# Two-layer modulated transformer with mLSTM, gated linear attention and latent attention

A Trainium2 kernel in Tile, and a series of changes to it. Each change is traced through the code, then its result is given.

For each layer, `mixer` computes an mLSTM branch, a gated linear attention (GLA) branch and a latent attention branch over five 128-token tiles, and `tail_half` applies the output mix, the norms and a gated feed-forward in three chunks. Many matmul operands are split by `hsplit` or `wsplit` into a high and a low F32R part, and `mm3` sums three products in PSUM. ScalarE does most copies and the table functions, VectorE and GpSimd most of the arithmetic, and the DMAs are issued from SP. Generators such as `ada` and `b_tiles` are advanced in between, so that modulation weights stream while other work runs. Tile orders reads and writes of each tile and hands out the slots of each tag.

## The inputs

The reference program's inputs, by name, type and shape:

~~~text
x_prompt: float32 [1, 128, 1024]
x_sample: float32 [1, 512, 1024]
state_mlstm_C: float32 [1, 2, 2, 4, 32, 64]
state_mlstm_n: float32 [1, 2, 2, 4, 32]
state_mlstm_m: float32 [1, 2, 2, 4]
state_gla_S: float32 [1, 2, 2, 4, 32, 64]
cache_mla_ckv: float32 [1, 2, 128, 128]
cache_mla_krope: float32 [1, 2, 128, 32]
c: float32 [1, 1024]
c_ctx: float32 [1024]
w_ada: float32 [2, 1024, 6144]
b_ada: float32 [2, 6144]
w_in: float32 [2, 1024, 2000]
m_gate_b: float32 [2, 16]
m_norm_g: float32 [2, 256]
g_w2: float32 [2, 2, 16, 128]
g_b2: float32 [2, 2, 128]
g_norm_g: float32 [2, 256]
a_q_norm_g: float32 [2, 256]
a_kv_norm_g: float32 [2, 128]
a_w_uq: float32 [2, 256, 768]
a_w_ukv: float32 [2, 128, 1024]
w_out: float32 [2, 1024, 1024]
ln1_g: float32 [2, 1024]
ln1_b: float32 [2, 1024]
w_ffn_gate: float32 [2, 1024, 2816]
w_ffn_up: float32 [2, 1024, 2816]
w_ffn_down: float32 [2, 2816, 1024]
ln2_g: float32 [2, 1024]
ln2_b: float32 [2, 1024]
~~~

## The kernel

This version passes the check below. Parts that the changes do not touch are left out, as marked.

~~~python
import numpy as np
import concourse.bass as bass
import concourse.tile as tile
from concourse import mybir
F32 = mybir.dt.float32
F32R = mybir.dt.float32r
AF = mybir.ActivationFunctionType
ALU = mybir.AluOpType
AX = mybir.AxisListType
PSUM = bass.MemoryType.PSUM
DRAM = bass.MemoryType.DRAM
L = 2
D = 1024
NT = 5
FF = 2816
NM = FF // 128
ALPHA = (2 * L) ** 0.25
KSC = 32 ** -0.5
ASC = 96 ** -0.5
CHUNKS = (8, 7, 7)
LEVELS = (64, 32, 16, 8, 4, 2, 1)
NSEG = len(LEVELS) + 2
HALF = 64 * len(LEVELS)
GN = (256, 384)
GO = (0, 256)
EXP_LN_SET = 6
def tcol(t):
    return (0, t * 128) if t < 2 else (1, (t - 2) * 128)
def build(nc, tc, I, O, dbg=None, layers=L, stop=None):
    V, S, P, T = nc.vector, nc.scalar, nc.gpsimd, nc.tensor
    def dma(out, in_):
        return nc.sync.dma_start(out=out, in_=in_)
    def pool(name, bufs=1, **kw):
        return tc.tile_pool(name=name, bufs=bufs, reuse_waits="tile", **kw)
    def act(out, in_, f, **kw):
        return S.activation(out=out, in_=in_, func=f, **kw)
    def tt(out, a, b, op, e=V):
        return e.tensor_tensor(out=out, in0=a, in1=b, op=op)
    def ts(out, a, s1, s2, o0, o1=None, e=V):
        if o1 is None:
            return e.tensor_scalar(out, a, s1, None, op0=o0)
        return e.tensor_scalar(out, a, s1, s2, op0=o0, op1=o1)
    def stt(out, a, s, b, o0, o1, e=V):
        return e.scalar_tensor_tensor(out=out, in0=a, scalar=s, in1=b, op0=o0, op1=o1)
    def mm(out, lhsT, rhs, start=True, stop=True):
        return T.matmul(out, lhsT, rhs, start=start, stop=stop)
    def mm3(out, a, b, start, stop):
        mm(out, a[0], b[0], start, False)
        mm(out, a[0], b[1], False, False)
        mm(out, a[1], b[0], False, stop)
    def show(name, ap):
        if dbg is not None:
            dbg(name, ap)
    def load_set(k):
        return S.add_instruction(mybir.InstLoadActFuncSet(name=nc.get_next_instruction_name(), act_func_set_id=k))
    ADD, SUB, MUL, MAX, MIN = ALU.add, ALU.subtract, ALU.mult, ALU.max, ALU.min
# ... lines 57 to 60 left out
    dram = top.enter_context(tc.tile_pool(name="dram", bufs=1, space=DRAM))
    hp = top.enter_context(pool("hp"))
    psl = top.enter_context(tc.tile_pool(name="psl", bufs=1, space=PSUM, reuse_waits="tile"))
    where, ring, turn = {"a": (psl, 2, 1)}, {}, {}
    def psum(name, **tags):
        st = ExitStack()
        p = st.enter_context(tc.tile_pool(name=name, bufs=1, space=PSUM, reuse_waits="tile", side="right"))
        for t, (n, w) in tags.items():
            where[t] = (p, n, w)
            ring[t] = t
        return st
    def pt(t, name):
        turn[t] = turn.get(t, -1) + 1
        u = ring[t][turn[t] % len(ring[t])]
        p, n, w = where[u]
        return p.tile([128, 512] if w == 1 else [128, w, 512], F32, tag=u, bufs=n, name=name)
    def pa(name="pa"):
        return pt("a", name)
    def pb(name="pb"):
        return pt("b", name)
    def pq(name="pq"):
        return pt("q", name)
    RAW, SPL, TAIL = 4, 3, 2
    def raw(name="raw"):
        return wp.tile([128, 1024], F32, tag="raw", bufs=RAW, name=name)
    def wsplit(src, n=1024, own=None, e=V):
        r = raw()
        dma(r[:, :n] if len(src.shape) == 2 else
            r[:, :n].rearrange("p (a b) -> p a b", a=src.shape[1]), src)
        p, tag, bufs = own or (wp, "w", SPL)
        h = p.tile([128, 1024], F32R, tag=tag + "h", bufs=bufs, name="wh")
        l = p.tile([128, 1024], F32R, tag=tag + "l", bufs=bufs, name="wl")
        act(h[:, :n], r[:, :n], AF.Copy)
        tt(l[:, :n], r[:, :n], h[:, :n].bitcast(F32), SUB, e=e)
        return h, l
    ident = cst.tile([128, 128], F32, name="ident")
    dma(ident, I["c_ident"])
    ones = cst.tile([128, 1], F32, name="ones")
    V.memset(ones, 1.0)
    maskT = cst.tile([128, 2, 128], F32, name="maskT")
    lvm = cst.tile([128, 6, 32], F32, name="lvm")
    expd = cst.tile([64, 2, 128], F32, name="expd")
    wseg = cst.tile([128, 2, NSEG * 128], F32R, name="wseg")
# ... lines 104 to 114 left out
    cT = cst.tile([128, 8, 2], F32, name="cT")
    dma(cT, I["cT"])
    scT = cst.tile([128, 8, 32], F32, name="scT")
# ... lines 118 to 120 left out
    grow = dram.tile([L, 2, 2, 1024], F32, name="grow")
    xsp = dram.tile([NT, 128, 1024], F32, name="xsp")
    modT = {}
    behind = {}
    arp = {}
    def araw(name):
        return arp[0].tile([128, 512], F32, tag="araw", bufs=3, name=name)
    def ada(l, grp):
        if l not in modT:
            modT[l] = cst.tile([128, 4, 8, 2], F32, name=f"modT{l}")
        mt = modT[l]
        acc = pt("c", "ada")
        for k in range(8):
            r = arp[0].tile([128, 2048], F32, tag="araw4", bufs=1, name="araw")
            dma(r, I["w_ada"][l, k * 128:(k + 1) * 128, grp * 2048:(grp + 1) * 2048])
            for j in range(4):
                mm(acc[32 * j:32 * j + 32, :], scT[:, k, :], r[:, 512 * j:512 * j + 512], k == 0, k == 7)
            if k < 7:
                yield
        rows = arp[0].tile([128, 512], F32, tag="adar", bufs=1, name="adar")
        for j in range(4):
            dma(rows[32 * j:32 * j + 32, :],
                I["b_ada"][l:l + 1, grp * 2048 + j * 512: grp * 2048 + (j + 1) * 512].to_broadcast([32, 512]))
        tt(rows, acc, rows, ADD)
        tr = pt("c", "adaT")
        for b in range(4):
            T.transpose(tr[:, b * 128:(b + 1) * 128], rows[:, b * 128:(b + 1) * 128], ident)
        trv = tr.rearrange("p (b j c) -> p b j c", b=4, j=4)
        parts = {0: ((0, 0), (1, 2)), 1: ((2, 2),), 2: ((3, 0),)}[grp]
        for part, j0 in parts:
            V.tensor_copy(mt[:, part].rearrange("p (j b) c -> p b j c", j=2), trv[:, :, j0:j0 + 2, 0:2])
        if grp:
            j0 = 0 if grp == 1 else 2
            for j in range(2):
                dma(grow[l, grp - 1, :, j * 512:(j + 1) * 512], rows[32 * (j0 + j):32 * (j0 + j) + 2, :])
        yield
    sel = cst.tile([128, 2, 32], F32, name="sel")
    V.memset(sel, 0.0)
    for c in range(2):
        V.memset(sel[:, c, c:c + 1], 1.0)
    def ada_lanes(l, part):
        if l not in modT:
            modT[l] = cst.tile([128, 4, 8, 2], F32, name=f"modT{l}")
        for hf in range(2):
            cols = slice(part * 1024 + hf * 512, part * 1024 + hf * 512 + 512)
            A = [arp[0].tile([128, 512], F32, tag=f"aacc{c}", bufs=1, name="aacc") for c in range(2)]
            for k in range(8):
# ... lines 168 to 174 left out
                else:
                    stt(A[0], r, scT[:, k, 0:1], A[0], MUL, ADD)
                    pr_ = arp[0].tile([128, 512], F32, tag="aprod", bufs=2, name="aprod")
# ... lines 178 to 180 left out
            rows = arp[0].tile([128, 128], F32, tag="arows", bufs=2, name="arows")
# ... lines 182 to 198 left out
    def affine(l, which, ln):
        mt = modT[l]
        A = cst.tile([128, 8, 2], F32, tag="affA", bufs=2, name="affA")
        B = cst.tile([128, 8, 2], F32, tag="affB", bufs=2, name="affB")
# ... lines 203 to 206 left out
        else:
            g = cst.tile([128, 2, 8], F32, tag="lnfm", bufs=2, name="lnfm")
# ... lines 209 to 215 left out
    feat = [(hp.tile([128, 8, GN[g]], F32R, name=f"h{g}"), hp.tile([128, 8, GN[g]], F32R, name=f"l{g}")) for g in range(2)]
    def hT_tiles():
        return feat
    def to_hT(z, t, AB, hT, tmp_pool):
        g, o = tcol(t)
        c = 0 if t == 0 else 1
        A, B = AB
        for hf in range(2):
# ... lines 224 to 227 left out
            tmp = tmp_pool.tile([128, 4, 128], F32, tag="hTtmp", bufs=2, name="hTtmp")
# ... lines 229 to 238 left out
    def rstd_small(out, a, tp, eps, n):
        pr = a.shape[0]
        ae = tp.tile([128, n], F32, tag=f"rs_a{n}", bufs=2, name="rs_a")[:pr]
        y = tp.tile([128, n], F32, tag=f"rs_y{n}", bufs=2, name="rs_y")[:pr]
        t1 = tp.tile([128, n], F32, tag=f"rs_t{n}", bufs=2, name="rs_t")[:pr]
        if n == 1:
            ts(ae, a, eps, -0.5, ADD, MUL)
            act(y, ae, AF.Ln, scale=-2.0)
            act(y, y, AF.Exp, scale=-0.5)
            stt(t1, y, ae, y, MUL, MUL)
            stt(out, t1, 1.5, y, ADD, MUL)
            return
        ts(ae, a, eps, None, ADD)
        act(y, ae, AF.Ln)
        act(y, y, AF.Exp, scale=-0.5)
        tt(t1, y, y, MUL)
        stt(t1, t1, -0.5, ae, MUL, MUL)
        stt(out, t1, 1.5, y, ADD, MUL)
    def hsplit(h, l, src, e=V):
        act(h, src, AF.Copy)
        tt(l, src, h.bitcast(F32), SUB, e=e)
    def first_units(l):
        return [(I["w_inM"][l], 112), (I["w_inA"][l, 3], 128), (I["w_inA"][l, 4], 128)]
    def mixer(l, hT, adas, pm0, ws=None):
# ... lines 263 to 266 left out
        misc = pr.tile([112, 640], F32, name="misc")
# ... lines 268 to 274 left out
        qg = g0.tile([128, 640], F32, name="qg")
        kg = g0.tile([128, 640], F32, name="kg")
        gn = g0.tile([128, 512], F32, name="gn")
        dma(gn, I["gn"][l:l + 1, :].to_broadcast([128, 512]))
        b2 = g0.tile([128, 256], F32, name="b2")
        dma(b2, I["g_b2"][l:l + 1, :].to_broadcast([128, 256]))
        gw2 = g0.tile([96, 256], F32, name="gw2")
        dma(gw2[64:96, :], I["g_w2"][l])
        def weave(n):
            for _ in range(n):
                next(adas, None)
# ... lines 286 to 296 left out
        def b_tiles(q, evac, wv=0):
            ws = []
            for u in range(2):
                weave(wv)
                ws.append(wsplit(I["w_inB"][l, q, u]))
            for t in range(NT):
                g, o = tcol(t)
                h, lo = hT[g]
                acc = pa("accB")
                for k in range(8):
                    wh, wl = ws[k // 4]
                    c = slice((k % 4) * 256, (k % 4) * 256 + 256)
                    mm3(acc[:, :256], (h[:, k, o:o + 128], lo[:, k, o:o + 128]), (wh[:, c], wl[:, c]), k == 0, k == 7)
                evac(acc[:, :256], t)
                yield
        def b_quarter(q, evac, wv=0):
            for _ in b_tiles(q, evac, wv):
                pass
        m1 = ExitStack()
        mp = m1.enter_context(pool(f"ml{l}"))
        qm = mp.tile([128, 640], F32, name="qm")
        km = mp.tile([128, 640], F32, name="km")
        v1 = mp.tile([128, NT, 4, 65], F32, name="v1")
# ... lines 320 to 338 left out
        R = [64, NT, 128]
        def row(name):
            return mp.tile(R, F32, name=name)
        F_, I_ = row("rowF"), row("rowI")
        P.memset(F_, 0.0)
        P.memset(I_, 0.0)
        gb = mp.tile([64, 2], F32, name="gbias")
# ... lines 346 to 350 left out
        bc = mp.tile([64, 2, NT, 128], F32, name="rowBC")
# ... lines 352 to 356 left out
        rmask = mp.tile([64, 2, 640], F32, name="rmask")
        dma(rmask, I["c_reset"])
        fw, bw = (slice(0, 32), slice(None)), (slice(32, 64), slice(None, None, -1))
        def scan(out, d0, d1, init, o0, o1):
            for i in (fw, bw):
                V.tensor_tensor_scan(out[i], d0[i], d1[i], init, op0=o0, op1=o1)
# ... lines 363 to 365 left out
        BU = mp.tile([64, 2, NT], F32, name="BU")
# ... lines 367 to 369 left out
        mi = mp.tile([64, 2, NT], F32, name="mi")
        mo = mp.tile([64, NT], F32, name="mo")
# ... lines 372 to 377 left out
        dc = mp.tile([64, NT], F32, name="dc")
        tt(dc, mi[:, 1], mi[:, 0], ADD)
        act(dc, dc, AF.Exp)
        mt_ = mp.tile([64, 2, NT], F32, name="mt_")
# ... lines 382 to 384 left out
        for d in range(2):
            dma(O["m"][l, d], mo[32 * d:32 * d + 4, 0:1])
        mib = mt_[:, 0].unsqueeze(2).to_broadcast(R)
        dlb = mt_[:, 1].unsqueeze(2).to_broadcast(R)
        M_ = row("rowM")
        tt(M_, bc[:, 1], mib, MAX)
        it_ = rmask[:, 0].rearrange("p (a b) -> p a b", a=NT)
        tt(it_, mib, M_, SUB)
        act(it_, it_, AF.Exp)
        tt(bc[:, 0], bc[:, 0], M_, ADD)
        eg = rmask[:, 1].rearrange("p (a b) -> p a b", a=NT)
        act(eg, bc[:, 0], AF.Exp, scale=-1.0)
        tt(e_, I_, dlb, ADD)
        act(e_, e_, AF.Exp)
        tok = mp.tile([128, 3, NT, 2, 4], F32, name="tok")
        for i, (src, sc) in enumerate(((I_, -1.0), (e_, KSC), (eg, 1.0))):
            tr = pb("tokT")
            for t in range(NT):
                T.transpose(tr[:, t * 64:(t + 1) * 64], src[:, t], ident[:64, :64])
            act(tok[:, i], tr[:, :NT * 64].rearrange("p (t d r) -> p t d r", t=NT, d=2)[:, :, :, 0:4], AF.Copy, scale=sc)
        dce = mp.tile([128, 2, NT], F32, name="dce")
        dps = pb("dps")
# ... lines 407 to 409 left out
        qi = mp.tile([128, 2, 512], F32, name="qi")
# ... lines 411 to 414 left out
        CS = {}
        for d in range(2):
            for j in range(1, 5):
                CS[d, j] = mp.tile([128, 4, 65], F32, name=f"C{d}{j}")
                dma(CS[d, j], I["cinit"][l, d].rearrange("p (h v) -> p h v", h=4))
        kt_ = mp.tile([128, NT, 128], F32, name="kt_")
        for t in range(NT):
            tr = pb("kT")
            T.transpose(tr[:, :128], km[:, t * 128:(t + 1) * 128], ident)
            act(kt_[:, t], tr[:, :128], AF.Copy)
        def pos2tile(d, j):
            return 0 if j == 0 else (j if d == 0 else 5 - j)
        Cout = mp.tile([128, 2, 65], F32, name="Cout")
        Cc = {}
        for d in range(2):
            Cc[d] = mp.tile([128, 65], F32, tag=f"Cc{d}", bufs=2, name="Cc")
            dma(Cc[d], I["ccinit"][l, d])
        for j in range(0, 4):
            for d in range(2):
                t = pos2tile(d, j)
                kw = mp.tile([128, 4, 32], F32, tag="kw", bufs=2, name="kw")
                tt(kw, kt_[:, t].rearrange("p (h d) -> p h d", h=4),
                   tok[:, 1, t, d].unsqueeze(2).to_broadcast([128, 4, 32]), MUL)
                U = pb("U")
                for h in range(4):
                    mm(U[32 * h:32 * h + 32, 0:65], kw[:, h], v1[:, t, h])
                if j == 0:
                    V.tensor_copy(Cout[:, d], U[:, 0:65])
                else:
                    c_ = mp.tile([128, 65], F32, tag=f"Cc{d}", bufs=2, name="Cc")
                    stt(c_, Cc[d], dce[:, d, j:j + 1], U[:, 0:65], MUL, ADD)
                    Cc[d] = c_
                    for h in range(4):
                        r = slice(32 * h, 32 * h + 32)
                        act(CS[d, j + 1][r, h], c_[r], AF.Copy)
                if j == 0:
                    dma(O["C"][l, d].rearrange("h d v -> (h d) v"), Cout[:, d, 0:64])
                    dma(O["n"][l, d].rearrange("h d -> (h d)").unsqueeze(1), Cout[:, d, 64:65])
        mouts = {}
        ssq = pp.tile([128, 2, NT, 4], F32, name="ssq")
        for t in range(NT):
            c = slice(t * 128, (t + 1) * 128)
            hr = mp.tile([128, 2, 4, 65], F32, tag="hr", bufs=2, name="hr")
# ... lines 458 to 463 left out
            for d in range(2):
                Mb = Mbs[d]
                Dt = mp.tile([128, 4, 128], F32, tag="Dt", bufs=3, name="Dt")
# ... lines 467 to 487 left out
            dn = mp.tile([128, 2, 4, 1], F32, tag="dn", bufs=2, name="dn")
# ... lines 489 to 491 left out
            hs = mp.tile([128, 4, 64], F32, tag="hs", bufs=2, name="hs")
            tt(hr[:, :, :, 0:64], hr[:, :, :, 0:64], dn.to_broadcast([128, 2, 4, 64]), MUL)
            tt(hs, hr[:, 0, :, 0:64], hr[:, 1, :, 0:64], ADD)
            mean = mp.tile([128, 4], F32, tag="mean", bufs=2, name="mean")
            V.tensor_reduce(mean, hs, AX.X, ADD)
            ts(mean, mean, -1.0 / 64, None, MUL)
            hc = mouts[t] = pp.tile([128, 4, 64], F32, tag="hc", bufs=NT, name="hc")
# ... lines 499 to 501 left out
        ms_ = mp.tile([128, NT * 4], F32, name="ms_")
        ts(ms_, ssq[:, 0].rearrange("p a b -> p (a b)"), 1.0 / 64, None, MUL)
        mrs = mp.tile([128, NT, 4], F32, name="mrs")
# ... lines 505 to 508 left out
        gv = g0.tile([128, NT, 256], F32, name="gv")
        qh = [pp.tile([128, 2, 128], F32, name=f"qh{t}") for t in range(NT)]
        kh = [pp.tile([128, 2, 128], F32, name=f"kh{t}") for t in range(NT)]
        zball = g0.tile([128, NT, 256], F32, name="zb")
        zb = [zball[:, t] for t in range(NT)]
        totd = g0.tile([128, NT, 2], F32, name="totd")
        ORD = (0, 1, 4, 2, 3)
        def evs(dst, sc=1.0):
            return lambda a, c: act(dst[:, c], a, AF.Copy, scale=sc)
        def gla_gates(t, n):
# ... lines 519 to 521 left out
            ze = g0.tile([128, 2, 256], F32, tag="ze", bufs=1, name="ze")[:, 0:n]
# ... lines 523 to 528 left out
        def lg_split(t):
            lg = [g0.tile([128, 256], F32R, tag=n, bufs=1, name=n) for n in ("lgh", "lgl")]
            hsplit(lg[0], lg[1], zb[t])
            return lg
        def ep_mm(out, lg, d, c0, n):
            w = wseg[:, d, c0:c0 + n]
            mm(out, lg[0][:, d * 128:(d + 1) * 128], w, True, False)
            mm(out, lg[1][:, d * 128:(d + 1) * 128], w, False, True)
        def gla_ends(t):
# ... lines 538 to 543 left out
            kx = g0.tile([128, 2, 128], F32, tag="kx", bufs=2, name="kx")
# ... lines 545 to 551 left out
        def gla_keys(t, kx):
            tr = pa("khT")
            for d in range(2):
                T.transpose(tr[:, d * 128:(d + 1) * 128], kx[:, d], ident)
            act(kh[t], tr[:, :256].rearrange("p (d x) -> p d x", d=2), AF.Copy)
        gate, mixs = {}, {}
        acq = [pp.tile([128, 640], F32, name=f"acq{i}") for i in range(2)]
        akv = pp.tile([128, 640], F32, name="akv")
        def evg(q):
            def f(acc, t):
                e = gate[q, t]
                if q:
                    raw_ = gp.tile([128, 256], F32, tag="graw", bufs=2, name="graw")
                    V.tensor_copy(raw_, acc)
                    acc = raw_
                act(e, acc, AF.Exp, scale=-1.0)
                act(e, e, AF.Ln, bias=1.0)
                act(e, e, AF.Exp, scale=-1.0)
                tt(e, e, gn[:, q * 256:(q + 1) * 256], MUL, e=P)
                if q:
                    tt(e, e, raw_, MUL, e=P)
                else:
                    tt(mouts[t], mouts[t], e.rearrange("p (h v) -> p h v", h=4), MUL, e=P)
            return f
# ... lines 576 to 586 left out
        agn = pp.tile([128, 3], F32, name="agn")
# ... lines 588 to 590 left out
        def evlat(i):
            def f(a, c):
                act(srcs[i][:, c], a, AF.Copy)
            return f
        ra_ = pp.tile([128, 15], F32, name="ra_")
        def sums_lat(i):
            sq = pp.tile([128, 640], F32, tag="sq2", bufs=1, name="sq2")
            act(sq, srcs[i], AF.Square)
            ssp = pa("ssp")
            for t in range(NT):
                mm(ssp[:, t:t + 1], sq[:, t * 128:(t + 1) * 128], ones[:, 0:1])
            ts(ra_[:, 5 * i:5 * i + 5], ssp[:, 0:5], (1.0 / 256, 1.0 / 256, 1.0 / 128)[i], None, MUL)
# ... lines 603 to 606 left out
        g1 = ExitStack()
        gp = g1.enter_context(pool(f"gla{l}"))
        for t in range(NT):
            gate[0, t] = gp.tile([128, 256], F32, tag="gate", bufs=NT, name="gate")
            gate[1, t] = kh[t].rearrange("p a b -> p (a b)")
        Stt = {}
        for d in range(2):
            for j in range(1, 5):
                Stt[d, j] = gp.tile([128, 256], F32, name=f"S{d}{j}")
                dma(Stt[d, j], I["sinit"][l, d])
        Sout = gp.tile([128, 2, 64], F32, name="Sout")
        Sc = {}
        for d in range(2):
            Sc[d] = gp.tile([128, 64], F32, tag=f"Sc{d}", bufs=1, name="Sc")
            dma(Sc[d], I["scinit"][l, d])
        sums_lat(2)
        q2 = b_tiles(2, evg(0), wv=3)
        for j in range(0, 4):
            next(q2)
            for d in range(2):
                t = pos2tile(d, j)
                U = pa("U2")
                for h in range(4):
                    mm(U[32 * h:32 * h + 32, 0:64], kh[t][:, d, 32 * h:32 * h + 32], gv[:, t, 64 * h:64 * h + 64])
                if j == 0:
                    V.tensor_copy(Sout[:, d], U[:, 0:64])
                    dma(O["S"][l, d].rearrange("h d v -> (h d) v"), Sout[:, d])
                else:
                    stt(Sc[d], Sc[d], totd[:, t, d:d + 1], U[:, 0:64], MUL, ADD)
                    for h in range(4):
                        r, v = slice(32 * h, 32 * h + 32), slice(64 * h, 64 * h + 64)
                        act(Stt[d, j + 1][r, v], Sc[d][r], AF.Copy)
        tt(ra_[:, 5:10], ra_[:, 5:10], ra_[:, 0:5], ADD)
        rr = gp.tile([128, 10], F32, name="rr")
        rstd_small(rr, ra_[:, 5:15], gp, 1e-6, 10)
        weave(100)
        ads.close()
        g2 = ExitStack()
        gi = g2.enter_context(pool(f"glat{l}"))
        Xqe = [gi.tile([128, 4, 8, 128], F32, name=f"Xqe{j}") for j in range(2)]
        for x_ in Xqe:
            P.memset(x_, 0.0)
        def gla_levels(t):
            c = slice(t * 128, (t + 1) * 128)
            lg = lg_split(t)
            E = {}
            for n, dirs in (("EK", (0, 1)), ("EQ", (1, 0))):
                E[n] = gi.tile([128, 7, 2, 64], F32, tag=n, bufs=1, name=n)
# ... lines 655 to 658 left out
            Xk = gi.tile([128, 7, 128], F32, tag="Xk", bufs=2, name="Xk")
            Xq = gi.tile([128, 8, 128], F32, tag="Xq", bufs=1, name="Xq")
            for i, hw in enumerate(LEVELS):
                def v(a):
                    return a.rearrange("p (n s h) -> p s n h", s=2, h=hw)
                def e(a):
                    return a[:, i].rearrange("p s (n h) -> p s n h", h=hw)
# ... lines 666 to 673 left out
        def gla_scores(t, Xk, xe):
            A = gi.tile([128, 4, 128], F32, tag="At", bufs=2, name="At")
            lw_, lv = pb("lw"), pq("lv").rearrange("p a b -> p (a b)")
            for b in range(4):
                o = slice(32 * b, 32 * b + 32)
                ob = slice(32 * (b ^ 1), 32 * (b ^ 1) + 32)
                mm(lw_[o, 256:384], Xk[:, 1, o], xe[:, :, 1, ob])
            for i in range(2, 8):
                for b in range(4):
                    o = slice(32 * b, 32 * b + 32)
                    k_ = Xk[:, i, o] if i < 7 else kg[:, t * 128 + 32 * b:t * 128 + 32 * b + 32]
                    mm(lv[o, 128 * (i - 2):128 * (i - 1)], k_, xe[:, :, i, o])
            f, s_ = slice(0, 64), slice(64, 128)
            mm(lw_[f, 0:256], Xk[:, 0, f], xe[:, :, 0, s_])
            mm(lw_[s_, 0:256], Xk[:, 0, s_], xe[:, :, 0, f])
            am = gi.tile([128, 6, 4, 32], F32, tag="am", bufs=1, name="am")
            tt(am, lv[:, 0:768].rearrange("p (i h c) -> p i h c", i=6, h=4),
               lvm.unsqueeze(2).to_broadcast([128, 6, 4, 32]), MUL)
            tt(am[:, 0:3], am[:, 0:3], am[:, 3:6], ADD)
            tt(am[:, 0], am[:, 0], am[:, 1], ADD)
            w0 = lw_[:, 0:256].rearrange("p (h c) -> p h c", h=4)
            w1 = lw_[:, 256:384].rearrange("p (h c) -> p h c", h=4)
            act(A[f, :, s_], w0[f], AF.Copy)
            act(A[s_, :, f], w0[s_], AF.Copy)
            for b in range(4):
                o = slice(32 * b, 32 * b + 32)
                ob = slice(32 * (b ^ 1), 32 * (b ^ 1) + 32)
                act(A[o, :, ob], w1[o], AF.Copy)
                tt(A[o, :, o], am[o, 0], am[o, 2], ADD)
            return A
        def gla_rows(t, A):
            o = pb("go")
            if t:
                for d in range(2):
                    j = t if d == 0 else 5 - t
                    mm(o[:, :256], qh[t][:, d], Stt[d, j], d == 0, False)
            for h in range(4):
                mm(o[:, 64 * h:64 * h + 64], A[:, h], gv[:, t, 64 * h:64 * h + 64], not t, not t or h == 3)
            go = qh[t].rearrange("p d (a v) -> p (d a) v", a=2)
            V.tensor_copy(go, o[:, :256].rearrange("p (h v) -> p h v", h=4))
            sqr = g0.tile([128, 2, 256], F32, tag="ze", bufs=1, name="sqr")[:, 0].rearrange("p (h v) -> p h v", h=4)
            act(sqr, go, AF.Square)
            V.tensor_reduce(ssq[:, 1, t], sqr, AX.X, ADD)
        def scale_latents(j):
            for t0, n in ((0, 4), (4, 1)):
                R_ = pa("Rb")
                for i in range(n):
                    T.transpose(R_[:, i * 128:(i + 1) * 128],
                                rr[:, 5 * j + t0 + i:5 * j + 1 + t0 + i].to_broadcast([128, 128]), ident)
                c = slice(t0 * 128, (t0 + n) * 128)
                for i in ((0, 1), (2,))[j]:
                    stt(srcs[i][:, c], srcs[i][:, c], agn[:, i:i + 1], R_[:, :n * 128], MUL, MUL)
        def q_acc(m, g, acc):
            c = slice(GO[g], GO[g] + GN[g])
            w = slice(m * 128, (m + 1) * 128)
            for k in range(2):
                mm3(acc[:, :GN[g]], (wuq[k][0][:, w], wuq[k][1][:, w]), (hT[g][0][:, 6 + k], hT[g][1][:, 6 + k]), k == 0, k == 1)
            return acc[:, :GN[g]], c
        def rope_part(m, dst):
            for g in range(2):
                ac_, c = q_acc(m, g, pa("racc"))
                act(dst[:, c], ac_, AF.Copy)
# ... lines 736 to 738 left out
        X = {0: gla_levels(0)}
        scale_latents(0)
        for t in range(NT):
# ... lines 742 to 748 left out
            gla_rows(t, gla_scores(t, *X[t]))
            if t == 1:
                scale_latents(1)
            if t == 3:
                wuq = [wsplit(I["w_uq"][l, k]) for k in range(2)]
                wkv = wsplit(I["w_ukv"][l])
                for i in range(2):
                    for g in range(2):
                        hsplit(hT[g][0][:, 6 + i], hT[g][1][:, 6 + i], acq[i][:, GO[g]:GO[g] + GN[g]])
                rope_part(4, acq[0])
                rope_part(6, acq[1])
        a4 = gp.tile([128, NT * 4], F32, name="a4")
        ts(a4, ssq[:, 1].rearrange("p a b -> p (a b)"), 1.0 / 64, None, MUL)
        rs4 = pp.tile([128, NT, 4], F32, name="rs4")
        rstd_small(rs4.rearrange("p a b -> p (a b)"), a4, gp, 1e-6, NT * 4)
        rss = [rs4[:, t] for t in range(NT)]
        g2.close()
        lat2 = ExitStack()
        qp = lat2.enter_context(pool(f"qa{l}", side="right"))
        ckv = (qp.tile([128, 768], F32R, name="ckvh"), qp.tile([128, 768], F32R, name="ckvl"))
        krs = [qp.tile([32, 768], F32R, name=f"krs{j}") for j in range(2)]
        tr = pa("ckT")
        T.transpose(tr[:, 0:128], akv[:, 0:128], ident)
        T.transpose(tr[:, 128:160], misc[0:32, 0:128], ident[0:32, 0:32])
        cko = qp.tile([128, 160], F32, name="cko")
        V.tensor_copy(cko, tr[:, 0:160])
        dma(O["ckv"][l], cko[:, 0:128])
        dma(O["kr"][l], cko[:, 128:160])
        nc_ = qp.tile([128, 128], F32, name="nc_")
        dma(nc_, I["ckvT"][l])
        for dst, src in ((slice(0, 128), akv[:, 0:128]), (slice(128, 256), nc_), (slice(256, 768), akv[:, 128:640])):
            hsplit(ckv[0][:, dst], ckv[1][:, dst], src)
        kc = nc_[0:32]
        dma(kc, I["krT"][l])
        cs = [pp.tile([128, 640], F32, tag="sq2", bufs=1, name="cs")[:, 0:512], akv[:, 0:512]]
# ... lines 784 to 789 left out
        for c, src in ((slice(0, 128), misc[0:32, 0:128]), (slice(128, 256), kc), (slice(256, 768), kr)):
            hsplit(krs[0][:, c], krs[1][:, c], src)
        g1.close()
        g0s.close()
        pm.close()
        pm = psum(f"ps_a{l}", q=(2, 2), b=(2, 1))
        qp = lat2.enter_context(pool(f"qb{l}", side="right"))
        qr = [[qp.tile([128, 640], F32R, name=f"qr{r}{i}") for i in range(2)] for r in range(2)]
        Kt = [[qp.tile([96, 768], F32R, name=f"K{i}{j}") for j in range(2)] for i in range(3)]
        sums = qp.tile([128, NT, 8], F32, name="sums")
        Vt = qp.tile([128, 6, 512], F32, name="Vt")
# ... lines 801 to 803 left out
        def rope(r):
            a, b = acq
            if r:
                rope_part(4 + r, a)
                yield
                rope_part(6 + r, b)
            tt(a[:, 128:640], a[:, 128:640], cs[0], MUL)
            tt(b[:, 128:640], b[:, 128:640], cs[1], MUL)
            tt(a[:, 128:640], a[:, 128:640], b[:, 128:640], ADD)
            hsplit(qr[r][0], qr[r][1], a)
            yield
        def vals():
            for kt in range(6):
                acc = pa("vacc")
                c = slice(kt * 128, (kt + 1) * 128)
                mm3(acc, (ckv[0][:, c], ckv[1][:, c]), (wkv[0][:, 512:1024], wkv[1][:, 512:1024]), True, True)
                act(Vt[:, kt], acc, AF.Copy)
                yield
        from itertools import chain
# ... lines 823 to 846 left out
        def proj(p, one=None):
            for hh in range(2):
                Qs[2 * p + hh] = [qp.tile([96, 640], F32R, tag=f"Q{j}", bufs=3, name="Qh") for j in range(2)]
# ... lines 850 to 854 left out
            def k_acc(cc, acc):
                c = slice(cc * 384, (cc + 1) * 384)
                mm3(acc[:, :384], (wkv[0][:, w], wkv[1][:, w]), (ckv[0][:, c], ckv[1][:, c]), True, True)
                return acc[:, :384], c
            def q_out(acc, c):
                for hh in range(2):
                    q = Qs[2 * p + hh]
                    hsplit(q[0][0:64, c], q[1][0:64, c], acc[64 * hh:64 * hh + 64])
            def k_out(acc, c):
                for hh in range(2):
                    k = Kt[(2 * p + hh) % 3]
                    hsplit(k[0][0:64, c], k[1][0:64, c], acc[64 * hh:64 * hh + 64])
# ... lines 867 to 879 left out
        def scores(h):
            q, k = Qs[h], Kt[h % 3]
            for t in range(1, NT):
                sp = pq("sp")
                for cc in range(2):
                    tc_, kc = slice(t * 128, (t + 1) * 128), slice(128 + cc * 320, 448 + cc * 320)
                    mm3(sp[:, cc, 0:320], (q[0][:, tc_], q[1][:, tc_]), (k[0][:, kc], k[1][:, kc]), True, True)
                nm = qp.tile([128, 1], F32, tag="nm", bufs=4, name="nm")
                V.tensor_reduce(nm, sp[:, :, 0:320], AX.XY, MAX, negate=True)
                Pt = (ap if h % 2 else qp).tile([128, 640], F32, tag="Pt", bufs=5, name="Pt")
                act(Pt.rearrange("p (a b) -> p a b", a=2), sp[:, :, 0:320], AF.Exp, bias=nm,
                    accum_out=sums[:, t, h:h + 1])
                rc = qp.tile([128, 1], F32, tag="rc", bufs=4, name="rc")
                V.reciprocal(rc, sums[:, t, h:h + 1])
                tt(Pt, Pt, rc.to_broadcast([128, 640]), MUL, e=P) if t % 4 else ts(Pt, Pt, rc, None, MUL)
                Ps[h, t] = Pt
        def prompt_scores(p):
            sp = pb("spp")
            for hh in range(2):
                h = 2 * p + hh
                q, k = Qs[h], Kt[h % 3]
                mm3(sp[:, hh * 128:(hh + 1) * 128], (q[0][:, 0:128], q[1][:, 0:128]), (k[0][:, 0:128], k[1][:, 0:128]),
                    True, True)
            nm = ap.tile([128, 2], F32, tag="nm2", bufs=2, name="nm2")
            V.tensor_reduce(nm, sp[:, 0:256].rearrange("p (a b) -> p a b", a=2), AX.X, MAX, negate=True)
            Pp[p] = ap.tile([128, 256], F32, tag="Pp", bufs=1, name="Pp")
            for hh in range(2):
                act(Pp[p][:, hh * 128:(hh + 1) * 128], sp[:, hh * 128:(hh + 1) * 128], AF.Exp, bias=nm[:, hh:hh + 1],
                    accum_out=sums[:, 0, 2 * p + hh:2 * p + hh + 1])
            rc = ap.tile([128, 2], F32, tag="rc2", bufs=2, name="rc2")
            V.reciprocal(rc, sums[:, 0, 2 * p:2 * p + 2])
            pv = Pp[p].rearrange("p (a b) -> p a b", a=2)
            tt(pv, pv, rc.unsqueeze(2).to_broadcast([128, 2, 128]), MUL, e=P)
        def ptile(h, kt):
            tr = pb("PT")
            for t in range(1, NT):
                T.transpose(tr[:, (t - 1) * 128:t * 128], Ps[h, t][:, kt * 128:(kt + 1) * 128], ident)
            PT = ap.tile([128, 512], F32, tag="PT", bufs=8, name="PT")
            if kt % 2:
                V.tensor_copy(PT, tr)
            else:
                act(PT, tr, AF.Copy)
            return PT
        def values(p, PA):
            O_ = pt("o", "O")
            PTp = ap.tile([128, 256], F32, tag="PTp", bufs=1, name="PTp")
            def out(c, src):
                for g in range(2):
                    lo, hi = max(c.start, GO[g]), min(c.stop, GO[g] + GN[g])
                    if lo < hi:
                        d = slice(lo - GO[g], hi - GO[g])
                        hsplit(mixT[g][0][:, 4 + p, d], mixT[g][1][:, 4 + p, d], src[:, lo - c.start:hi - c.start])
            def prompt_T():
                tr = pb("PTp")
                for hh in range(2):
                    T.transpose(tr[:, hh * 128:(hh + 1) * 128], Pp[p][:, hh * 128:(hh + 1) * 128], ident)
                V.tensor_copy(PTp, tr[:, 0:256])
            Op = pb("Op")
            def prompt_O():
                for hh in range(2):
                    h = 2 * p + hh
                    mm(Op[64 * hh:64 * hh + 64, 0:128], Vt[:, 0, h * 64:(h + 1) * 64], PTp[:, hh * 128:(hh + 1) * 128])
            PB = {}
            for kt in range(NT):
                PB[kt] = ptile(2 * p + 1, kt)
                if kt == 0:
                    prompt_T()
                if kt not in (1, 4):
                    continue
                ins = None
                ks = (1, 0) if kt == 1 else (4, 3, 2)
                for k in ks:
                    for hh in (1, 0):
                        h = 2 * p + hh
                        with tc.issue_after(ins.ins) if ins else nullcontext():
                            i_ = mm(O_[64 * hh:64 * hh + 64, :], Vt[:, 1 + k, h * 64:(h + 1) * 64], (PA[k], PB[k])[hh],
                                    k == 1, k == 2)
                        ins = ins or i_
                if kt == 1:
                    with tc.issue_after(ins.ins):
                        prompt_O()
            out(slice(0, 128), Op[:, 0:128])
            out(slice(128, 640), O_)
# ... lines 963 to 970 left out
        for p in range(4):
            scores(2 * p + 1)
            prompt_scores(p)
            PA = [ptile(2 * p, kt) for kt in range(NT)]
# ... lines 975 to 1009 left out
    def norm_rows(fp, x, t, st):
        mv = fp.tile([128, 2], F32, tag="mv", bufs=2, name="mv")
        V.bn_aggr(mv, st)
        rs = fp.tile([128, 1], F32, tag="lrs", bufs=2, name="lrs")
        rstd_small(rs, mv[:, 1:2], fp, 1e-5, 1)
        nb = fp.tile([128, 1], F32, tag="lnb", bufs=2, name="lnb")
        stt(nb, mv[:, 0:1], -1.0, rs, MUL, MUL)
        act(x, x, AF.Identity, scale=rs, bias=nb)
    def tail_half(l, mixT, xsrc, adas):
# ... lines 1019 to 1022 left out
        x = [fp.tile([128, 1024], F32, name=f"x{t}") for t in range(NT)]
# ... lines 1024 to 1026 left out
        def gates(n):
            gt = fp.tile([128, 2, 1024], F32, tag="grow", bufs=1, name="grow")
            for c in range(2):
                dma(gt[:, c], grow[l, n, c:c + 1].to_broadcast([128, 1024]))
            return gt
        def norm_weights(n):
            lw = fp.tile([128, 2, 1024], F32, name="lrow")
            for c in range(2):
                dma(lw[:, c], I["ln_rows"][l, 2 * n + c:2 * n + c + 1].to_broadcast([128, 1024]))
            return lw
        def evac_to_x(gt, hf, first, stats):
            def f(acc, t):
                c = slice(hf * 512, hf * 512 + 512)
                tmp = fp.tile([128, 512], F32, tag="etmp", bufs=2, name="etmp")
# ... lines 1041 to 1051 left out
        st = [fp.tile([128, 2, 6], F32, tag="st", bufs=NT, name="st") for t in range(NT)]
        def rows_out(t):
            o = O["yp"] if t == 0 else O["ys"][(t - 1) * 128:t * 128, :]
            for a in range(2):
                c = slice(512 * a, 512 * a + 512)
                tt(x[t][:, c], x[t][:, c], lw[:, 0, c], MUL, e=V if t > 2 else P)
                tt(x[t][:, c], x[t][:, c], lw[:, 1, c], ADD, e=V if t > 3 else P)
                dma(o[:, c], x[t][:, c])
        def norm_out(t):
            o = O["yp"] if t == 0 else O["ys"][(t - 1) * 128:t * 128, :]
            mv = fp.tile([128, 2], F32, tag="mv", bufs=2, name="mv")
            V.bn_aggr(mv, st[t])
            rs = fp.tile([128, 1], F32, tag="lrs", bufs=2, name="lrs")
# ... lines 1065 to 1071 left out
        def lhs_mix(k, t):
            g, o = tcol(t)
            return mixT[g][0][:, k, o:o + 128], mixT[g][1][:, k, o:o + 128]
        AB = affine(l, 1, (l, 0))
        hh = hT_tiles()
        def then(f, g):
            def h(acc, t):
                f(acc, t)
                return g(t)
            return h
        def after_mix(t):
            norm_rows(fp, x[t], t, st[t])
            return to_hT(x[t], t, AB, hh, fp)
# ... lines 1085 to 1088 left out
        st = [fp.tile([128, 2, 6], F32, tag="st", bufs=NT, name="st") for t in range(NT)]
        m0 = 0
        for ci, nm_ in enumerate(CHUNKS):
            gT = {}
            def gu(acc, w, g):
                for k in range(8):
                    c = slice(k * 128, (k + 1) * 128)
                    mm3(acc[:, :GN[g]], (w[0][:, c], w[1][:, c]), (hh[g][0][:, k], hh[g][1][:, k]), k == 0, k == 7)
            def gate_up(ms, first):
                ws, sgs = {}, {}
                for m in ms:
                    gT[m] = tuple(fp.tile([128, 640], F32R, tag=n, bufs=max(CHUNKS) + 1, name=n) for n in ("gh", "gl"))
                def w_of(m, n):
                    return wsplit(I["w_" + n][l, m], own=own if first and m == ms[0] else None, e=P if first else V)
# ... lines 1103 to 1121 left out
            def gate_(m, g, ws, sgs):
                pg = pa("pg")
                gu(pg, ws[m][0], g)
                sg = sgs[m, g] = fp.tile([128, 384], F32, tag="sg", bufs=4, name="sg")
                act(sg[:, :GN[g]], pg[:, :GN[g]], AF.Silu)
            def up_(m, g, ws, sgs):
                n = GN[g]
                pu = pa("pu")
                gu(pu, ws[m][1], g)
                sg, (gh, gl) = sgs[m, g], gT[m]
                behind[0] = tt(sg[:, :n], sg[:, :n], pu[:, :n], MUL)
                behind[1] = act(gh[:, GO[g]:GO[g] + n], sg[:, :n], AF.Copy)
                tt(gl[:, GO[g]:GO[g] + n], sg[:, :n], gh[:, GO[g]:GO[g] + n].bitcast(F32), SUB)
            m = m0
            while m < m0 + nm_:
# ... lines 1137 to 1139 left out
                if first:
                    lw0 = [fp.tile([128, 1024], F32, tag="tw" + a, bufs=2, name="lw0") for a in "hl"]
# ... lines 1142 to 1149 left out
            def lhs_g(k, t):
                return gT[m0 + k][0][:, t * 128:(t + 1) * 128], gT[m0 + k][1][:, t * 128:(t + 1) * 128]
            last = ci == len(CHUNKS) - 1
            if last:
                tc.keep_in_program_order(load_set(EXP_LN_SET))
                if l + 1 < layers:
                    for _ in adas:
                        pass
                    AB = affine(l + 1, 0, (l, 1))
# ... lines 1159 to 1184 left out
    def xin(t):
        return I["xp"] if t == 0 else I["xs"][(t - 1) * 128:t * 128, :]
# ... lines 1187 to 1191 left out
    xT = p0.tile([128, 8, 640], F32, name="xT")
    for t in range(NT):
        r = p0.tile([128, 1024], F32, tag="xrow", bufs=NT, name="xrow")
# ... lines 1195 to 1202 left out
    A0 = p0.tile([128, 8, 2], F32, name="A0")
    B0 = p0.tile([128, 8, 2], F32, name="B0")
    NQ, KQ, W = 4, 2, 256
    ada_ = pq("ada")
    WQ = (1,2)
    fu = []
    for src, M in first_units(0):
        fu.append((raw(), *(wp.tile([128, 1024], F32R, tag="w" + x, bufs=SPL, name="w" + x) for x in "hl"), src, M))
    for qt in range(NQ):
        acc = ada_[:, 0, (qt * W) % 512:(qt * W) % 512 + W]
        bias = p0.tile([64, W], F32, tag="adab", bufs=2, name="adab")
# ... lines 1214 to 1216 left out
        for k in range(8):
            r = p0.tile([128, 2, W], F32, tag="araw0", bufs=16, name="araw0")
# ... lines 1219 to 1228 left out
        rows = p0.tile([64, W], F32, tag="adar", bufs=2, name="adar")
# ... lines 1230 to 1254 left out
def _wseg():
    W = np.zeros((128, 2, NSEG, 128), np.float32)
# ... lines 1257 to 1270 left out
def _consts():
# ... lines 1272 to 1296 left out
    c["c_rope"] = np.stack([np.tile(cos, (4, 1)), np.tile(sin, (4, 1))], 1)
# ... lines 1298 to 1309 left out
    def mt(a):
        return a.reshape(L, 8, 128, a.shape[2]).transpose(0, 2, 1, 3).reshape(L, 128, -1)
    o["w_inA"] = np.stack([mt(a) for a in (acq[..., :128], acq[..., 128:], ackv, mq, mk, gq, gk)], 1)
    o["w_inM"] = mt(np.concatenate([akr, akr[..., sw], ga, mg], 2))
    def halves(a):
        n = a.shape[1] // 256
        return a.reshape(L, n, 2, 128, 2, 512).transpose(0, 4, 1, 3, 2, 5).reshape(L, 2, n, 128, 1024)
# ... lines 1317 to 1359 left out
OUTS = [("yp", (128, D)), ("ys", (512, D)), ("C", (L, 2, 4, 32, 64)), ("n", (L, 2, 4, 32)), ("m", (L, 2, 4)),
        ("S", (L, 2, 4, 32, 64)), ("ckv", (L, 128, 128)), ("kr", (L, 128, 32))]
def make():
    import concourse.bacc as bacc
    return bacc.Bacc("TRN2", target_bir_lowering=False, num_devices=1, dynamic_dma_scratch_size=2048)
def program(nc, arrays, **kw):
    I = {k: nc.dram_tensor(k, v.shape, mybir.dt.from_np(v.dtype), kind="ExternalInput").ap() for k, v in arrays.items()}
    O = {k: nc.dram_tensor("o_" + k, s, F32, kind="ExternalOutput").ap() for k, s in OUTS}
    O["m"] = O["m"].rearrange("l d (h a) -> l d h a", a=1)
    with tile.TileContext(nc, schedule_with_timeline_sim=True) as tc:
        build(nc, tc, I, O, **kw)
# ... lines 1371 to 1381 left out
~~~

## The check

Each version is built for the chip and then run in the instruction-level simulator with its race detector on. The run must end, and the outputs must be finite and agree with the reference within bounds. A version can fail by a data race (a PSUM bank conflict among them), a semaphore race, a deadlock, NaN or inf, wrong values, a read of memory that it has not written, or a refusal by the build. The simulator fills memory that was never written with NaN and refuses most reads of bytes that still belong to an earlier tile. Tile gives a tile its slot at its first write; tiles of one tag take their slots in the order in which the code first writes them, while other ready work may be reordered; a deadlock over slots is found when the kernel is built.

## Change 1, to the kernel above

~~~diff
--- before.py
+++ after.py
@@ -131,17 +131,18 @@
         mt = modT[l]
         acc = pt("c", "ada")
         for k in range(8):
-            r = arp[0].tile([128, 2048], F32, tag="araw4", bufs=1, name="araw")
-            dma(r, I["w_ada"][l, k * 128:(k + 1) * 128, grp * 2048:(grp + 1) * 2048])
             for j in range(4):
-                mm(acc[32 * j:32 * j + 32, :], scT[:, k, :], r[:, 512 * j:512 * j + 512], k == 0, k == 7)
+                r = araw("araw")
+                dma(r, I["w_ada"][l, k * 128:(k + 1) * 128, grp * 2048 + j * 512: grp * 2048 + (j + 1) * 512])
+                mm(acc[32 * j:32 * j + 32, :], scT[:, k, :], r, k == 0, k == 7)
             if k < 7:
                 yield
-        rows = arp[0].tile([128, 512], F32, tag="adar", bufs=1, name="adar")
+        bias = araw("adab")
         for j in range(4):
-            dma(rows[32 * j:32 * j + 32, :],
+            dma(bias[32 * j:32 * j + 32, :],
                 I["b_ada"][l:l + 1, grp * 2048 + j * 512: grp * 2048 + (j + 1) * 512].to_broadcast([32, 512]))
-        tt(rows, acc, rows, ADD)
+        rows = araw("adar")
+        tt(rows, acc, bias, ADD)
         tr = pt("c", "adaT")
         for b in range(4):
             T.transpose(tr[:, b * 128:(b + 1) * 128], rows[:, b * 128:(b + 1) * 128], ident)
@@ -388,7 +389,7 @@
         dlb = mt_[:, 1].unsqueeze(2).to_broadcast(R)
         M_ = row("rowM")
         tt(M_, bc[:, 1], mib, MAX)
-        it_ = rmask[:, 0].rearrange("p (a b) -> p a b", a=NT)
+        it_ = row("rowIt")
         tt(it_, mib, M_, SUB)
         act(it_, it_, AF.Exp)
         tt(bc[:, 0], bc[:, 0], M_, ADD)
@@ -723,16 +724,6 @@
                 c = slice(t0 * 128, (t0 + n) * 128)
                 for i in ((0, 1), (2,))[j]:
                     stt(srcs[i][:, c], srcs[i][:, c], agn[:, i:i + 1], R_[:, :n * 128], MUL, MUL)
-        def q_acc(m, g, acc):
-            c = slice(GO[g], GO[g] + GN[g])
-            w = slice(m * 128, (m + 1) * 128)
-            for k in range(2):
-                mm3(acc[:, :GN[g]], (wuq[k][0][:, w], wuq[k][1][:, w]), (hT[g][0][:, 6 + k], hT[g][1][:, 6 + k]), k == 0, k == 1)
-            return acc[:, :GN[g]], c
-        def rope_part(m, dst):
-            for g in range(2):
-                ac_, c = q_acc(m, g, pa("racc"))
-                act(dst[:, c], ac_, AF.Copy)
         for _ in q2:
             pass
         q3 = b_tiles(3, evg(1))
@@ -746,17 +737,11 @@
             if t == 3:
                 for _ in q3:
                     pass
+                wuq = [wsplit(I["w_uq"][l, k]) for k in range(2)]
+                wkv = wsplit(I["w_ukv"][l])
             gla_rows(t, gla_scores(t, *X[t]))
             if t == 1:
                 scale_latents(1)
-            if t == 3:
-                wuq = [wsplit(I["w_uq"][l, k]) for k in range(2)]
-                wkv = wsplit(I["w_ukv"][l])
-                for i in range(2):
-                    for g in range(2):
-                        hsplit(hT[g][0][:, 6 + i], hT[g][1][:, 6 + i], acq[i][:, GO[g]:GO[g] + GN[g]])
-                rope_part(4, acq[0])
-                rope_part(6, acq[1])
         a4 = gp.tile([128, NT * 4], F32, name="a4")
         ts(a4, ssq[:, 1].rearrange("p a b -> p (a b)"), 1.0 / 64, None, MUL)
         rs4 = pp.tile([128, NT, 4], F32, name="rs4")
@@ -765,6 +750,7 @@
         g2.close()
         lat2 = ExitStack()
         qp = lat2.enter_context(pool(f"qa{l}", side="right"))
+        cq = (qp.tile([128, 2, 640], F32R, name="cqh"), qp.tile([128, 2, 640], F32R, name="cql"))
         ckv = (qp.tile([128, 768], F32R, name="ckvh"), qp.tile([128, 768], F32R, name="ckvl"))
         krs = [qp.tile([32, 768], F32R, name=f"krs{j}") for j in range(2)]
         tr = pa("ckT")
@@ -774,6 +760,8 @@
         V.tensor_copy(cko, tr[:, 0:160])
         dma(O["ckv"][l], cko[:, 0:128])
         dma(O["kr"][l], cko[:, 128:160])
+        for i in range(2):
+            hsplit(cq[0][:, i], cq[1][:, i], acq[i])
         nc_ = qp.tile([128, 128], F32, name="nc_")
         dma(nc_, I["ckvT"][l])
         for dst, src in ((slice(0, 128), akv[:, 0:128]), (slice(128, 256), nc_), (slice(256, 768), akv[:, 128:640])):
@@ -789,6 +777,12 @@
         tt(kr, kr, krt, ADD)
         for c, src in ((slice(0, 128), misc[0:32, 0:128]), (slice(128, 256), kc), (slice(256, 768), kr)):
             hsplit(krs[0][:, c], krs[1][:, c], src)
+        def q_acc(m, g, acc):
+            c = slice(GO[g], GO[g] + GN[g])
+            w = slice(m * 128, (m + 1) * 128)
+            for k in range(2):
+                mm3(acc[:, :GN[g]], (wuq[k][0][:, w], wuq[k][1][:, w]), (cq[0][:, k, c], cq[1][:, k, c]), k == 0, k == 1)
+            return acc[:, :GN[g]], c
         g1.close()
         g0s.close()
         pm.close()
@@ -801,12 +795,15 @@
         for i in range(3):
             for j in range(2):
                 dma(Kt[i][j][64:96, :].bitcast(F32), krs[j].bitcast(F32))
+        def rope_part(r, m, dst):
+            for g in range(2):
+                ac_, c = q_acc(m, g, pa("racc"))
+                act(dst[:, c], ac_, AF.Copy)
         def rope(r):
             a, b = acq
-            if r:
-                rope_part(4 + r, a)
-                yield
-                rope_part(6 + r, b)
+            rope_part(r, 4 + r, a)
+            yield
+            rope_part(r, 6 + r, b)
             tt(a[:, 128:640], a[:, 128:640], cs[0], MUL)
             tt(b[:, 128:640], b[:, 128:640], cs[1], MUL)
             tt(a[:, 128:640], a[:, 128:640], b[:, 128:640], ADD)
~~~

The change streams ada's weights, bias and rows through the araw ring, gives it_ its own row, and splits the query latents into cq after the GLA loop instead of into hT, with wuq loaded earlier. Two things are to be checked: whether cq takes the scaled acq before rope_part overwrites acq, and whether the three araw buffers can turn over while bias and rows are both live.

`hsplit(cq[0][:, i], cq[1][:, i], acq[i])` stands after `g2.close()`, behind `scale_latents(0)`, which runs before the loop over `t`. The early `rope_part(4, acq[0])` and `rope_part(6, acq[1])` are deleted. The remaining `rope_part` calls stand in `rope`, and their `act(dst[:, c], ac_, AF.Copy)` reads an accumulator built from `cq[0][:, k, c]` and `cq[1][:, k, c]` for both `k`. That write to `acq` follows the splits by data, and Tile also orders it behind their reads. The pass `r = 1` reads `cq` again, so the overwritten `acq` costs nothing.

The ring's order of first writes is 32 weight slices, then `bias`, then `rows`, over `bufs=3`. `bias` takes the slot of slice (k 7, j 1) and `rows` that of (7, 2); each of those is freed by its own single matmul into `acc`. Slice (7, 3) has the third slot and is already in flight. `tt(rows, acc, bias, ADD)` then needs only the 32 matmuls into `acc` and four bias DMAs. Later tiles wait for that add, the transposes and the `grow` stores, none of which needs a later ring tile.

Verdict: it passes the check.

Result: the version passed the check.

## Change 2, on top of change 1

~~~diff
--- before.py
+++ after.py
@@ -131,18 +131,17 @@
         mt = modT[l]
         acc = pt("c", "ada")
         for k in range(8):
+            r = arp[0].tile([128, 2048], F32, tag="araw4", bufs=1, name="araw")
+            dma(r, I["w_ada"][l, k * 128:(k + 1) * 128, grp * 2048:(grp + 1) * 2048])
             for j in range(4):
-                r = araw("araw")
-                dma(r, I["w_ada"][l, k * 128:(k + 1) * 128, grp * 2048 + j * 512: grp * 2048 + (j + 1) * 512])
-                mm(acc[32 * j:32 * j + 32, :], scT[:, k, :], r, k == 0, k == 7)
+                mm(acc[32 * j:32 * j + 32, :], scT[:, k, :], r[:, 512 * j:512 * j + 512], k == 0, k == 7)
             if k < 7:
                 yield
-        bias = araw("adab")
+        rows = arp[0].tile([128, 512], F32, tag="adar", bufs=1, name="adar")
         for j in range(4):
-            dma(bias[32 * j:32 * j + 32, :],
+            dma(rows[32 * j:32 * j + 32, :],
                 I["b_ada"][l:l + 1, grp * 2048 + j * 512: grp * 2048 + (j + 1) * 512].to_broadcast([32, 512]))
-        rows = araw("adar")
-        tt(rows, acc, bias, ADD)
+        tt(rows, acc, rows, ADD)
         tr = pt("c", "adaT")
         for b in range(4):
             T.transpose(tr[:, b * 128:(b + 1) * 128], rows[:, b * 128:(b + 1) * 128], ident)
@@ -389,7 +388,7 @@
         dlb = mt_[:, 1].unsqueeze(2).to_broadcast(R)
         M_ = row("rowM")
         tt(M_, bc[:, 1], mib, MAX)
-        it_ = row("rowIt")
+        it_ = rmask[:, 0].rearrange("p (a b) -> p a b", a=NT)
         tt(it_, mib, M_, SUB)
         act(it_, it_, AF.Exp)
         tt(bc[:, 0], bc[:, 0], M_, ADD)
@@ -886,9 +885,6 @@
                 Pt = (ap if h % 2 else qp).tile([128, 640], F32, tag="Pt", bufs=5, name="Pt")
                 act(Pt.rearrange("p (a b) -> p a b", a=2), sp[:, :, 0:320], AF.Exp, bias=nm,
                     accum_out=sums[:, t, h:h + 1])
-                rc = qp.tile([128, 1], F32, tag="rc", bufs=4, name="rc")
-                V.reciprocal(rc, sums[:, t, h:h + 1])
-                tt(Pt, Pt, rc.to_broadcast([128, 640]), MUL, e=P) if t % 4 else ts(Pt, Pt, rc, None, MUL)
                 Ps[h, t] = Pt
         def prompt_scores(p):
             sp = pb("spp")
@@ -903,10 +899,6 @@
             for hh in range(2):
                 act(Pp[p][:, hh * 128:(hh + 1) * 128], sp[:, hh * 128:(hh + 1) * 128], AF.Exp, bias=nm[:, hh:hh + 1],
                     accum_out=sums[:, 0, 2 * p + hh:2 * p + hh + 1])
-            rc = ap.tile([128, 2], F32, tag="rc2", bufs=2, name="rc2")
-            V.reciprocal(rc, sums[:, 0, 2 * p:2 * p + 2])
-            pv = Pp[p].rearrange("p (a b) -> p a b", a=2)
-            tt(pv, pv, rc.unsqueeze(2).to_broadcast([128, 2, 128]), MUL, e=P)
         def ptile(h, kt):
             tr = pb("PT")
             for t in range(1, NT):
@@ -920,7 +912,20 @@
         def values(p, PA):
             O_ = pt("o", "O")
             PTp = ap.tile([128, 256], F32, tag="PTp", bufs=1, name="PTp")
+            Rs = ap.tile([128, 640], F32, tag="Rs", bufs=1, name="Rs")
+            def sums_T():
+                rc = qp.tile([128, NT, 2], F32, tag="rc", bufs=2, name="rc")
+                V.reciprocal(rc, sums[:, :, 2 * p:2 * p + 2])
+                R_ = pa("R")
+                for t in range(NT):
+                    o = Op[:, 128:256] if t == 0 else R_[:, (t - 1) * 128:t * 128]
+                    for hh in range(2):
+                        mm(o[64 * hh:64 * hh + 64], rc[:, t, hh:hh + 1].to_broadcast([128, 64]), ident)
+                act(Rs[:, 0:128], Op[:, 128:256], AF.Copy)
+                act(Rs[:, 128:640], R_, AF.Copy)
             def out(c, src):
+                tt(Rs[:, c], src, Rs[:, c], MUL)
+                src = Rs[:, c]
                 for g in range(2):
                     lo, hi = max(c.start, GO[g]), min(c.stop, GO[g] + GN[g])
                     if lo < hi:
@@ -941,6 +946,8 @@
                 PB[kt] = ptile(2 * p + 1, kt)
                 if kt == 0:
                     prompt_T()
+                if kt == 2:
+                    sums_T()
                 if kt not in (1, 4):
                     continue
                 ins = None
~~~

The change restores araw4, adar and the rmask view for it_, and moves softmax normalisation from Pt and Pp to the value outputs through Rs. Two things are to be checked: whether sums_T's matmuls into Op[:, 128:256] leave prompt_O's results in Op[:, 0:128] intact, and whether Rs holds, for each head half and query column, the reciprocal of that query's sum.

`Op` is one bank of 512 fp32 columns. `prompt_O`, at `kt == 1`, writes columns 0 to 127, and `sums_T`, at `kt == 2`, writes 128 to 255 with `mm`'s default `start=True`. By the Trainium skill's page "PSUM — Partial Sum Buffer", such a start clears the written bits of the bank in the quadrants it touches, but no data. Each `prompt_O` matmul is a group of its own, and nothing accumulates onto columns 0 to 127 afterwards, so the cleared bits are never consulted and the results stay.

`scores` and `prompt_scores` put the sums of query tile `t` in `sums[:, t, h]`, one query per partition, before `values(p)` is called. With `rc[:, t, hh:hh + 1]` broadcast to 64 columns as `lhsT` and `ident` as `rhs`, output row m, column n is `rc[n, t, hh]`. Rows `64 * hh` to `64 * hh + 63` therefore carry head `2 * p + hh`. Tile 0 lands in `Rs[:, 0:128]` and tiles 1 to 4 in `Rs[:, 128:640]`, the column order of `Op` and `O_`. `out` multiplies each unnormalised value by its own query's reciprocal.

Verdict: it passes the check.

Result: the version passed the check.

## Change 3, on top of change 1

~~~diff
--- before.py
+++ after.py
@@ -131,18 +131,17 @@
         mt = modT[l]
         acc = pt("c", "ada")
         for k in range(8):
+            r = arp[0].tile([128, 2048], F32, tag="araw4", bufs=1, name="araw")
+            dma(r, I["w_ada"][l, k * 128:(k + 1) * 128, grp * 2048:(grp + 1) * 2048])
             for j in range(4):
-                r = araw("araw")
-                dma(r, I["w_ada"][l, k * 128:(k + 1) * 128, grp * 2048 + j * 512: grp * 2048 + (j + 1) * 512])
-                mm(acc[32 * j:32 * j + 32, :], scT[:, k, :], r, k == 0, k == 7)
+                mm(acc[32 * j:32 * j + 32, :], scT[:, k, :], r[:, 512 * j:512 * j + 512], k == 0, k == 7)
             if k < 7:
                 yield
-        bias = araw("adab")
+        rows = arp[0].tile([128, 512], F32, tag="adar", bufs=1, name="adar")
         for j in range(4):
-            dma(bias[32 * j:32 * j + 32, :],
+            dma(rows[32 * j:32 * j + 32, :],
                 I["b_ada"][l:l + 1, grp * 2048 + j * 512: grp * 2048 + (j + 1) * 512].to_broadcast([32, 512]))
-        rows = araw("adar")
-        tt(rows, acc, bias, ADD)
+        tt(rows, acc, rows, ADD)
         tr = pt("c", "adaT")
         for b in range(4):
             T.transpose(tr[:, b * 128:(b + 1) * 128], rows[:, b * 128:(b + 1) * 128], ident)
@@ -389,7 +388,7 @@
         dlb = mt_[:, 1].unsqueeze(2).to_broadcast(R)
         M_ = row("rowM")
         tt(M_, bc[:, 1], mib, MAX)
-        it_ = row("rowIt")
+        it_ = rmask[:, 0].rearrange("p (a b) -> p a b", a=NT)
         tt(it_, mib, M_, SUB)
         act(it_, it_, AF.Exp)
         tt(bc[:, 0], bc[:, 0], M_, ADD)
@@ -616,10 +615,6 @@
                 Stt[d, j] = gp.tile([128, 256], F32, name=f"S{d}{j}")
                 dma(Stt[d, j], I["sinit"][l, d])
         Sout = gp.tile([128, 2, 64], F32, name="Sout")
-        Sc = {}
-        for d in range(2):
-            Sc[d] = gp.tile([128, 64], F32, tag=f"Sc{d}", bufs=1, name="Sc")
-            dma(Sc[d], I["scinit"][l, d])
         sums_lat(2)
         q2 = b_tiles(2, evg(0), wv=3)
         for j in range(0, 4):
@@ -633,10 +628,9 @@
                     V.tensor_copy(Sout[:, d], U[:, 0:64])
                     dma(O["S"][l, d].rearrange("h d v -> (h d) v"), Sout[:, d])
                 else:
-                    stt(Sc[d], Sc[d], totd[:, t, d:d + 1], U[:, 0:64], MUL, ADD)
                     for h in range(4):
                         r, v = slice(32 * h, 32 * h + 32), slice(64 * h, 64 * h + 64)
-                        act(Stt[d, j + 1][r, v], Sc[d][r], AF.Copy)
+                        stt(Stt[d, j + 1][r, v], Stt[d, j][r, v], totd[r, t, d:d + 1], U[r, 0:64], MUL, ADD)
         tt(ra_[:, 5:10], ra_[:, 5:10], ra_[:, 0:5], ADD)
         rr = gp.tile([128, 10], F32, name="rr")
         rstd_small(rr, ra_[:, 5:15], gp, 1e-6, 10)
@@ -690,8 +684,8 @@
             am = gi.tile([128, 6, 4, 32], F32, tag="am", bufs=1, name="am")
             tt(am, lv[:, 0:768].rearrange("p (i h c) -> p i h c", i=6, h=4),
                lvm.unsqueeze(2).to_broadcast([128, 6, 4, 32]), MUL)
-            tt(am[:, 0:3], am[:, 0:3], am[:, 3:6], ADD)
-            tt(am[:, 0], am[:, 0], am[:, 1], ADD)
+            ac = gi.tile([128, 4, 32], F32, tag="ac", bufs=1, name="ac")
+            V.tensor_reduce(ac, am.rearrange("p i h c -> p h c i"), AX.X, ADD)
             w0 = lw_[:, 0:256].rearrange("p (h c) -> p h c", h=4)
             w1 = lw_[:, 256:384].rearrange("p (h c) -> p h c", h=4)
             act(A[f, :, s_], w0[f], AF.Copy)
~~~

The change restores araw4, adar and the rmask view for it_, carries the GLA state in Stt's diagonal blocks instead of Sc, and sums am with one tensor_reduce into ac. Two things are to be checked: whether the diagonal blocks of A receive the sum over all six slices of am, and whether Stt[d, 1]'s diagonal blocks start from the state that scinit gave Sc.

`am` holds six masked slices, for `i` from 2 to 7. In the version it starts from, `am[:, 0:3]` takes in `am[:, 3:6]`, slice 0 takes in slice 1, and `tt(A[o, :, o], am[o, 0], am[o, 2], ADD)` completes the sum of six. Here `V.tensor_reduce(ac, ...)` does sum all six, but into `ac`, which no line reads. The `tt` into `A[o, :, o]` is untouched and still reads `am[o, 0]` and `am[o, 2]`, now bare slices. Only `i = 2` and `i = 4`, the levels 16 and 4, reach the 32 x 32 diagonal blocks. Levels 8, 2 and 1 are lost, and so is `i = 7`, the product with `kg`.

`Stt[d, 1]` is written only by the `sinit` load, and `gla_rows` already uses it at position 1, so its diagonal blocks are the state entering that position. The new `stt` makes the same product and sum per row as `Sc` did.

The states hold, but `gla_rows` multiplies the incomplete `A` by `gv`. Every token's GLA row is finite and wrong, and the error passes into the layer's output and all of the next layer.

Verdict: it gives wrong values.

Result: the version gave wrong values.

~~~text
output 0 (1, 128, 1024): relative error 2.714e-01 (under 2e-2 is asked for); farthest at (0, 24, 335): 0.6239886283874512 for 3.1144564151763916
output 1 (1, 512, 1024): relative error 3.236e-01 (under 2e-2 is asked for); farthest at (0, 86, 877): 1.5993008613586426 for 5.633119583129883
output 2 (1, 2, 2, 4, 32, 64): relative error 2.003e-01 (under 2e-2 is asked for); farthest at (0, 1, 1, 0, 6, 15): 0.9863735437393188 for 1.861509919166565
output 3 (1, 2, 2, 4, 32): relative error 1.215e-01 (under 2e-2 is asked for); farthest at (0, 1, 1, 0, 12): 0.10409633070230484 for 0.37449678778648376
output 4 (1, 2, 2, 4): relative error 9.447e-02 (under 2e-2 is asked for); farthest at (0, 1, 1, 0): 1.7644519805908203 for 1.4067306518554688
[cut]
~~~
